# A change to a kernel

A Trainium2 kernel in raw Bass. Each change is traced through the code before it is run; then its result is given, and at the end why.

## The inputs

From the reference program:

~~~python
D_MODEL = 1024
BATCH = 1
SEQ = 256
DEPTH = 1
CHUNK = 64
EPS = 1e-6
LRU_WIDTH = D_MODEL
LRU_HEADS = 8
LRU_HEAD_DIM = LRU_WIDTH // LRU_HEADS
LRU_CONV = 4
LRU_C = 8.0
CONV_WIDTH = D_MODEL
CONV_GROUPS = 8
CONV_K = 3
N_BRANCHES = 2
IN_COLS = 2 * LRU_WIDTH + 3 * CONV_WIDTH + N_BRANCHES * D_MODEL
PEER_HEADS = 8
PEER_NKEYS = 128
PEER_N = PEER_NKEYS * PEER_NKEYS
PEER_DKEY = 256
PEER_HALF = PEER_DKEY // 2
PEER_TOPK = 16
PEER_BLOCK = 128
DEPTH_2 = 2
N_MIXERS = 4
ROPE_THETA = 500000.0
Q_BLOCK = 128
LN_EPS = 1e-5
RMS_EPS = 1e-6
MAX_POS_OFFSET = 4096
DIFF_HEADS = 8
DIFF_HEAD_DIM = 64
FOX_HEADS = 16
FOX_HEAD_DIM = 64
MLA_HEADS = 16
MLA_NOPE = 64
MLA_ROPE = 32
MLA_V = 64
MLA_Q_RANK = 384
MLA_KV_RANK = 256
MOBA_HEADS = 16
MOBA_HEAD_DIM = 64
MOBA_BLOCK = 256
MOBA_TOPK = 3
MOBA_Q_CHUNK = 32
PARTIAL_ROT = 64 // 4
D_FF = 2816
CONV_WIDTH_2 = 3
DEEPNORM_ALPHA = (2 * DEPTH_2) ** 0.25
DEEPNORM_BETA = (8 * DEPTH_2) ** -0.25
_drawn_inputs = setup_inputs
def setup_inputs(seed=0):
    out = dict(first_inputs(seed))
    for name, value in second_inputs(seed + 1).items():
        if name != "x":
            out[name + "_2"] = value
    return out
def setup_inputs(seed=0):
    import zlib
    import numpy as np
    out = dict(_drawn_inputs(seed))
    spreads = {}
    factors = {'b_a': 37.703,
     'b_x': 25.341,
     'diff_lambda_q2_2': 8.0,
     'diff_lambda_k2_2': 8.0,
     'diff_subln_g_2': 86.277,
     'ffn_conv_b_2': 8.0,
     'diff_lambda_q1_2': 64.0,
     'diff_lambda_k1_2': 8.0}
    for name, (base, spread) in spreads.items():
        noise = np.random.default_rng([zlib.crc32(name.encode()), seed]).standard_normal(out[name].shape)
        drawn = base * np.exp(spread * noise) if base else spread * noise
        out[name] = __import__('jax').numpy.asarray(drawn.astype(out[name].dtype))
    for name, factor in factors.items():
        out[name] = (out[name] * factor).astype(out[name].dtype)
    return out
~~~

## The kernel

This version passes the check below. Parts that the changes do not touch are left out, as marked.

~~~python
import math
from contextlib import ExitStack
import numpy as np
import concourse.bass as bass
from concourse import mybir
F32 = mybir.dt.float32
F32R = mybir.dt.float32r
I32 = mybir.dt.int32
U32 = mybir.dt.uint32
ALU = mybir.AluOpType
ACT = mybir.ActivationFunctionType
AX = mybir.AxisListType
SEQ, D = 256, 1024
PARTS = 128
TB = SEQ // PARTS
KC = D // PARTS
HALF = 512
EPS_RMS, EPS_LN = 1e-6, 1e-5
MIX_GROUPS = 7
HEADS, NKEYS, TOPK = 8, 128, 16
D_FF = 2816
FF_CHUNKS = D_FF // PARTS
ALPHA = 4 ** 0.25
LAMBDA_INIT = 0.8 - 0.6 * math.exp(0.0)
SCALE = 64 ** -0.5
MASKED = -1e30
GELU_C, GELU_A = math.sqrt(2.0 / math.pi), 0.044715
TWO_PI_PARTS = (6.28125, 0.0019350051879882812, 3.019916050561733e-07)
ROUND = 1.5 * 2.0 ** 23
G1, CA, CAB, BA, BX, LAM, CB, G2, SP4, NSP4, HBA, HBX = 0, 1, 5, 6, 7, 8, 9, 12, 13, 14, 15, 16
NP = 17
IDENT, PERM, IOTA, FREQ, HSEL = 0, 128, 256, 384, 385
NCONST = 401
EARLY_OF_ROUND = (3, 4, 4, 9)
EARLY = sum(EARLY_OF_ROUND)
LATE = NKEYS - EARLY
ARENA = 32768
class Chain:
    def __init__(self, eng, sem):
        self.eng, self.sem, self.base, self.n = eng, sem, 0, 0
        self.it, self.per = None, 0
    def enter(self, it, per, rounds_before=0):
        self.it, self.per = it, per
        self.start, self.first = self.base + self.n, rounds_before
        self.base, self.n = self.start, 0
    def leave(self, rounds):
        assert self.n == self.per, (self.n, self.per)
        self.base, self.n, self.it = self.start + rounds * self.per, 0, None
    def step(self, ins):
        ins.then_inc(self.sem, 1)
        self.n += 1
        return ins
    def wait(self):
        if self.it is None:
            self.eng.wait_ge(self.sem, self.base + self.n)
        else:
            self.eng.wait_ge(self.sem, (self.it - self.first) * self.per + (self.base + self.n))
    def link(self, ins):
        self.step(ins)
        self.wait()
STREAM = [("mix", 8 * KC), ("mix_out", KC), ("query", 16), ("expert", NKEYS + LATE),
          ("diff_v", KC), ("diff_qk", 16), ("diff_out", KC), ("ffn0", 3 * FF_CHUNKS),
          ("fox_f", 1), ("fox_v", KC), ("fox_qk", 16), ("fox_out", KC), ("ffn1", 3 * FF_CHUNKS)]
TOTAL = sum(n for _, n in STREAM)
RING = 4
def start_of(phase):
    count = 0
    for name, n in STREAM:
        if name == phase:
            return count
        count += n
    raise KeyError(phase)
class Piece:
    def __init__(self, phase, k, it=0, per=0):
        assert per % RING == 0 or isinstance(it, int)
        self.n = (start_of(phase) if phase else 0) + k
        self.it, self.per = it, per
        if isinstance(it, int):
            self.n, self.it, self.per = self.n + it * per, 0, 0
    @property
    def slot(self):
        return self.n % RING
    @property
    def before(self):
        return self.n // RING if isinstance(self.it, int) else self.it * (self.per // RING) + self.n // RING
    @property
    def count(self):
        return self.n // RING + 1 if isinstance(self.it, int) else self.it * (self.per // RING) + (self.n // RING + 1)
    @property
    def loads(self):
        return 16 * self.count if isinstance(self.it, int) else self.it * (16 * self.per // RING) + 16 * (self.n // RING + 1)
    def later(self, k):
        p = Piece(None, 0)
        p.n, p.it, p.per = self.n + k, self.it, self.per
        return p
def piece_u(j, it=0):
    return Piece("expert", j if j < 3 else 2 * j - 2, it, 8)
def piece_v(j, it=0):
    return Piece("expert", 2 * j + 3, it, 8) if j < LATE - 3 else Piece("expert", j + LATE, it, 4)
def piece_gate(l, n, it=0):
    return Piece(f"ffn{l}", 3 * n - 1 if n else 0, it, 12)
def piece_up(l, n, it=0):
    return Piece(f"ffn{l}", 3 * n if n else 1, it, 12)
def piece_out(l, n, it=0):
    return Piece(f"ffn{l}", 3 * n + 4 if n < FF_CHUNKS - 1 else 3 * n + 2, it, 12)
def build(nc, x, w_mix, w_gate, w_out, w_query, keys, u_tab, v_tab, diff_qk, diff_v, diff_out,
# ... lines 107 to 109 left out
    with ctx:
        def sb(name, shape, dt=F32):
            return ctx.enter_context(nc.sbuf_tensor(name, shape, dt))
        def sem(name):
            return ctx.enter_context(nc.semaphore(name))
# ... lines 115 to 128 left out
        ps = ctx.enter_context(nc.psum_tensor("ps", [PARTS, 8 * HALF], F32))
        def bank(b, lo=0, n=HALF):
            return ps[:, b * HALF + lo:b * HALF + lo + n]
        def cols(t, p, lo=0, n=D):
            return t[:, p.slot * D + lo:p.slot * D + lo + n]
        def part(lo, n):
            return arena[:, lo:lo + n]
        def at(t, start, n):
            return t[:, bass.ds(start, n)]
        def chunk_of(t, k):
            return t[:, k * SEQ:(k + 1) * SEQ]
        def weights_of(token, j, j_end):
            return arena[:, :].rearrange("p (j t) -> p j t", t=SEQ)[:, j:j_end, bass.ds(token, 4)].rearrange("p j t -> p t j")
        def coefficients(j, it):
            return coef[j % 2] if j < LATE else at(arena, it * (4 * SEQ) + j * SEQ, SEQ)
        def act_tokens(g):
            return (3,) if g % 2 == 0 else (2, 3)
        def scattered(g):
            return bank(g).rearrange("p (t j) -> p t j", t=4)
        def turned_part(t, n):
            return t[:, :].rearrange("p (c t) -> p c t", c=KC)[:, 4 * (n % 2):4 * (n % 2) + 4, n // 2 * PARTS:(n // 2 + 1) * PARTS]
# ... lines 150 to 171 left out
        M_OUT = 0
# ... lines 173 to 191 left out
        best = part(7744, 64)
        sel = part(7808, 3 * SEQ)
        expsum = part(8576, 32)
        early_u = [part(9216 + D * n, D) for n in range(4)]
# ... lines 196 to 230 left out
        turned_high, xc_high, merged_high, coef_high = (
            sem(n) for n in ("turned_high", "xc_high", "merged_high", "coef_high"))
        xc_low, merged_low, coef_low = (sem(n) for n in ("xc_low", "merged_low", "coef_low"))
        dve_steps, act_steps = sem("dve_steps"), sem("act_steps")
        pool_ready = sem("pool_ready")
# ... lines 236 to 244 left out
        q_ready, score_done, sc_ready, sc_used = (sem(n) for n in ("q_ready", "score_done", "sc_ready", "sc_used"))
        shifted_ready, exp_ready, sel_ready, sel_turned, chosen_ready = (
            sem(n) for n in ("shifted_ready", "exp_ready", "sel_ready", "sel_turned", "chosen_ready"))
        one_hots_ready, act_one_hots_ready = sem("one_hots_ready"), sem("act_one_hots_ready")
        distance_ready, scat_done, w_written = sem("distance_ready"), sem("scat_done"), sem("w_written")
        gelu_ready, coef_ready = sem("gelu_ready"), sem("coef_ready")
        xf_ready, early_done, early_gelu, early_weighed = (
            sem(n) for n in ("xf_ready", "early_done", "early_gelu", "early_weighed"))
        early_loaded = [sem(f"early_loaded{n}") for n in range(4)]
        angle_ready, rope_ready, lamdot_ready, lamexp_ready = (
# ... lines 255 to 264 left out
        def rounds(eng, n, body):
            body(0)
            with eng.Fori(1, n) as it:
                body(it)
        def opening(it):
            return isinstance(it, int) and it == 0
        def following(it, e):
            return (it, 1) if e == 0 else (it + 1, 0)
        GROUP_BANKS = (4, 0, 1, 4)
        def two_left(it):
            return not (isinstance(it, int) and it == HEADS // 2 - 1)
        def all_pairs(eng, body, n=4, chain=None, steps=0):
            body(0, 0)
            body(0, 1)
            with eng.Fori(1, n - 1) as it:
                if chain:
                    chain.enter(it, steps, 1)
                body(it, 0)
                body(it, 1)
            if chain:
                chain.leave(n - 2)
            body(n - 1, 0)
            body(n - 1, 1, last=True)
        def expert_steps(eng, step):
            step(0, 0)
            with eng.Fori(0, (LATE - 4) // 4) as it:
                for j in range(1, 5):
                    step(j, it)
            step(LATE - 3, 0)
            with eng.Fori(0, EARLY // 4) as it:
                for j in range(LATE - 2, LATE + 2):
                    step(j, it)
            for j in range(NKEYS - 2, NKEYS):
                step(j, 0)
        def ffn_steps(eng, step, chain=None, steps=0):
            step(0, 0)
            with eng.Fori(0, 4) as it:
                if chain:
                    chain.enter(it, 4 * steps)
                for n in range(1, 5):
                    step(n, it)
            if chain:
                chain.leave(4)
            for n in range(17, FF_CHUNKS):
                step(n, 0)
        @block.sync
        def _(sp):
            def load(p, src, n=D):
                if not (isinstance(p.before, int) and p.before == 0):
                    sp.wait_ge(slot_low[p.slot], p.before)
                sp.dma_start(cols(raw, p, 0, n), src).then_inc(slot_loaded[p.slot], 16)
            def pick(t, i):
                return t[i] if isinstance(i, int) else t[bass.ds(i, 1)].rearrange("o p n -> (o p) n")
            def mix_round(c):
                for g in range(MIX_GROUPS):
                    if opening(c) and g == 2:
                        sp.dma_start(params[:, :], params_in).then_inc(small_loaded, 16)
                        sp.dma_start(lambdas, lambdas_in.partition_broadcast(PARTS)).then_inc(small_loaded, 16)
                        sp.dma_start(subln[:, :], subln_in.partition_broadcast(PARTS)).then_inc(small_loaded, 16)
                    load(Piece("mix", g, c, 8), pick(w_mix[g], c))
                load(Piece("mix", 7, c, 8), pick(w_gate, c), 2 * PARTS)
            sp.dma_start(h_tok[:, D:2 * D], x[:, 1, :]).then_inc(x_loaded[1], 16)
            rounds(sp, KC, mix_round)
            sp.dma_start(ffn_params[:, :], ffn_params_in).then_inc(ffn_params_loaded, 16)
            sp.dma_start(keysT, keys).then_inc(keys_loaded, 16)
            for k in range(KC):
                load(Piece("mix_out", k), w_out[k])
            p = 0
            for it, early in enumerate(EARLY_OF_ROUND):
                for q in range(4 * it, 4 * it + 4):
                    load(Piece("query", q), w_query[q])
                if it == 3:
                    for j in range(3):
                        load(piece_u(j), u_tab[j])
                if it == 0:
                    sp.wait_ge(merged_ready, KC)
                for p in range(p, p + early):
                    if p >= 4:
                        sp.wait_ge(early_done, p - 3)
                    sp.dma_start(early_u[p % 4], u_tab[LATE + p]).then_inc(early_loaded[p % 4], 16)
                p += 1
                if it == 0:
                    sp.wait_ge(h_ready, TB)
                    sp.dma_start(h_saved, h_tok[:, :]).then_inc(h_kept, 16)
            def expert_step(j, it):
                if j == NKEYS - 2:
                    sp.wait_ge(coef_low, LATE)
                    sp.wait_ge(h_kept, 16)
                    sp.dma_start(h_back, h_saved).then_inc(h_back_loaded, 16)
                    sp.dma_start(rope[:, 0:SEQ].bitcast(I32), positions_in.partition_broadcast(PARTS)).then_inc(pos_loaded, 16)
                    sp.dma_start(mask, mask_in).then_inc(mask_loaded, 16)
                load(piece_v(j, it), pick(v_tab, it * 4 + j))
                if j < LATE - 3:
                    load(piece_u(j + 3, it), pick(u_tab, it * 4 + (j + 3)))
                if opening(it) and j == 0:
                    sp.wait_ge(one_hots_ready, SEQ // 4)
                    sp.wait_ge(act_one_hots_ready, SEQ // 4)
            expert_steps(sp, expert_step)
            def attention_weights(kind, v_src, qk_src, out_src):
                if kind == "fox":
                    load(Piece("fox_f", 0), fox_f)
                for k in range(KC):
                    load(Piece(f"{kind}_v", k), v_src[k])
                with sp.Fori(0, 4) as it:
                    for n in range(4):
                        load(Piece(f"{kind}_qk", n, it, 4), pick(qk_src, it * 4 + n))
                for k in range(KC):
                    load(Piece(f"{kind}_out", k), out_src[k])
            def ffn_weights(l):
                def step(n, it):
                    if n < FF_CHUNKS - 1:
                        load(piece_gate(l, n + 1, it), pick(ffn_in[l], it * 8 + (2 * n + 2)))
                        load(piece_up(l, n + 1, it), pick(ffn_in[l], it * 8 + (2 * n + 3)))
                    load(piece_out(l, n, it), pick(ffn_out[l], it * 4 + n))
                load(piece_gate(l, 0), ffn_in[l][0])
                load(piece_up(l, 0), ffn_in[l][1])
                ffn_steps(sp, step)
            attention_weights("diff", diff_v, diff_qk, diff_out)
            ffn_weights(0)
            attention_weights("fox", fox_v, fox_qk, fox_out)
            ffn_weights(1)
            for b in range(TB):
                sp.wait_ge(normed, 6 * TB + b + 1)
                sp.dma_start(out[:, b, :], h_tok[:, b * D:(b + 1) * D]).then_inc(stored, 16)
            sp.wait_ge(stored, 16 * TB)
        @block.gpsimd
        def _(pool):
            pool.memset(stats[:, :], -0.5).then_inc(pool_ready, 1)
            def inverse_roots(first, last):
                for n in range(TB * first, TB * last):
                    b = slice(n % TB, n % TB + 1)
                    pool.wait_ge(var_ready, n + 1)
                    pool.tensor_tensor(rstd[:, b], var[:, b], halfpow[:, b], ALU.pow).then_inc(rstd_ready, 1)
            pool.wait_ge(pool_ready, 1)
            inverse_roots(0, 3)
            pool.memset(ones256, 1.0).then_inc(pool_ready, 1)
            s = att_sems[0]
            with pool.Fori(0, HEADS) as it:
                pool.wait_ge(s["ovar_ready"], it + 1)
                pool.tensor_tensor(orstd, ovar, halfpow2, ALU.pow).then_inc(s["orstd_ready"], 1)
            inverse_roots(3, 4)
            pool.memset(bias_rows, 0.0).then_inc(pool_ready, 1)
            inverse_roots(4, 7)
        @block.scalar
        def _(a):
            chain = Chain(a, act_steps)
            a.dma_start(h_tok[:, 0:D], x[:, 0, :]).then_inc(x_loaded[0], 16)
            a.dma_start(consts[:, :], consts_in).then_inc(consts_loaded, 16)
            def load_rows(first, n):
                for r in range(n):
                    a.dma_start(rows[:, r * D:(r + 1) * D], rows_in[first + r:first + r + 1, :].partition_broadcast(PARTS)
                                ).then_inc(rows_loaded, 16)
            def sum_squares(k, centred):
                for b in range(TB):
                    if k >= 1:
                        a.wait_ge(h_ready, TB * (k - 1) + b + 1)
                    else:
                        a.wait_ge(x_loaded[b], 16)
                    bias = negmean[:, b:b + 1] if centred else 0.0
                    squares_of_h = tmp if k < 2 else part(15360, TB * D)
                    a.activation(squares_of_h[:, b * D:(b + 1) * D], h_tok[:, b * D:(b + 1) * D], ACT.Square,
                                 bias=bias, accum_out=sumsq[:, b:b + 1]).then_inc(sumsq_ready, 1)
            def take_high(p, n=D):
                a.wait_ge(slot_loaded[p.slot], p.loads)
                if not (isinstance(p.before, int) and p.before == 0):
                    a.wait_ge(slot_done[p.slot], p.before)
                a.activation(cols(high, p, 0, n), cols(raw, p, 0, n), ACT.Copy).then_inc(slot_high[p.slot], 1)
            def ahead(p, n=D):
                if p.n + RING < TOTAL:
                    take_high(p.later(RING), n)
            def evacuate_turned(k, gain=None):
                for n in range(4):
                    a.wait_ge(turned, 4 * k + n + 1)
                    if gain is None:
                        ins = a.activation(turned_part(xh, n), bank(n).rearrange("p (c t) -> p c t", c=4), ACT.Copy)
                    else:
                        for i in range(4):
                            c = 4 * (n % 2) + i
                            ins = a.activation(turned_part(xh, n)[:, i], bank(n, i * PARTS, PARTS), ACT.Copy,
                                               scale=params[:, c * NP + gain:c * NP + gain + 1])
                    ins.then_inc(turned_high, 1)
# ... lines 446 to 453 left out
            a.wait_ge(lam_neg, 1)
            a.activation(part(mx + 4200, KC), part(mx + 4200, KC), ACT.Exp, scale=-1.0).then_inc(lam_exp, 1)
            a.wait_ge(lamdot_ready, 1)
            a.activation(lam2, lam2, ACT.Exp).then_inc(lamexp_ready, 1)
            def take_root(n):
                a.wait_ge(m_ready, n)
                a.activation(root, msq, ACT.Sqrt, scale=0.25).then_inc(root_ready, 1)
            def merged_high_part(c):
                a.wait_ge(merged_ready, c + 1)
                a.activation(chunk_of(xh, c), part(M_OUT + c * SEQ, SEQ), ACT.Copy).then_inc(merged_high, 1)
            def mix_round(c, last=False):
                later = not opening(c)
                piece = [Piece("mix", g, c, 8) for g in range(8)]
                for g in range(3):
                    ahead(piece[g])
                if later:
                    take_root(c)
                    a.wait_ge(cv_done, c)
                a.activation(vb_sb, bank(1, 0, SEQ), ACT.Copy).then_inc(vb_ready, 1)
                a.wait_ge(xc_ready, c + 1)
                if later:
                    a.wait_ge(slot_done[3], piece[7].later(-8).count)
                a.activation(chunk_of(yh, 0), xc, ACT.Copy).then_inc(xc_high, 1)
                ahead(piece[3], 2 * PARTS)
                ahead(piece[4])
                if later:
                    a.wait_ge(ga_used, c)
                a.activation(sq, bank(3, 0, SEQ), ACT.Square).then_inc(sq_ready, 1)
                ahead(piece[5])
                a.wait_ge(inner_ready, c + 1)
                a.activation(tg, inner, ACT.Tanh, scale=GELU_C).then_inc(tg_ready, 1)
                ahead(piece[6])
                if later:
                    a.wait_ge(tm_used, c)
                a.activation(tm, bank(4), ACT.Tanh, scale=0.5).then_inc(tm_ready, 1)
                if last:
                    for k in range(KC - 1):
                        merged_high_part(k)
                ahead(piece[7])
                a.wait_ge(pst_ready, c + 1)
                if later:
                    a.wait_ge(merged_ready, c)
                a.activation(tr, bank(5, 0, SEQ), ACT.Tanh, scale=0.5, bias=pst[:, HBA:HBA + 1])
                a.activation(ti, bank(5, SEQ, SEQ), ACT.Tanh, scale=0.5, bias=pst[:, HBX:HBX + 1]).then_inc(ri_ready, 1)
                a.wait_ge(ri_ready, c + 1)
                a.activation(tt, tr, ACT.Tanh, scale=pst[:, SP4:SP4 + 1], bias=pst[:, SP4:SP4 + 1]).then_inc(tt_ready, 1)
                a.activation(decay, tr, ACT.Exp, scale=pst[:, NSP4:NSP4 + 1],
                             bias=pst[:, NSP4:NSP4 + 1]).then_inc(decay_ready, 1)
            mix_round(0)
            with a.Fori(1, KC - 1) as it:
                mix_round(it)
            mix_round(KC - 1, last=True)
            take_root(KC)
            merged_high_part(KC - 1)
            for c in range(KC):
                ahead(Piece("mix_out", c))
            sum_squares(1, False)
            evacuate_turned(1, G2)
            early = 0
            for it in range(4):
                for q in range(4):
                    p = Piece("query", 4 * it + q)
                    a.wait_ge(slot_done[p.slot], p.count)
                    if it >= 1:
                        a.wait_ge(score_done, it)
                    a.activation(qs[:, q * SEQ:(q + 1) * SEQ], bank(4 + q, 0, SEQ), ACT.Copy).then_inc(q_ready, 1)
                    if 4 * it + q < 15:
                        ahead(p)
                a.wait_ge(score_done, it + 1)
                if it >= 2:
                    a.wait_ge(sc_used, it - 1)
                for b in range(TB):
                    ins = a.activation(sc[it % 2][:, b * HALF:(b + 1) * HALF], bank(2 * (it % 2) + b), ACT.Copy)
                ins.then_inc(sc_ready, 1)
                for early in range(early, early + EARLY_OF_ROUND[it]):
                    a.wait_ge(early_done, early + 1)
                    a.activation(part((LATE + early) * SEQ, SEQ), bank(4 + early % 4, 0, SEQ), ACT.Gelu_apprx_tanh
                                 ).then_inc(early_gelu, 1)
                early += 1
            a.wait_ge(shifted_ready, 1)
            a.activation(sel[:, 0:SEQ], sel[:, 0:SEQ], ACT.Exp).then_inc(exp_ready, 1)
            v0, u0 = piece_v(0), piece_u(0)
            take_high(v0)
            ahead(u0)
            for b in range(2):
                a.wait_ge(sel_turned, b + 1)
                n = (2 - b) * SEQ
                a.activation(chosen[:, b * HALF:b * HALF + n], bank(b, 0, n), ACT.Copy).then_inc(chosen_ready, 1)
            a.activation(minus_weight, bank(0, 0, SEQ), ACT.Copy, scale=-1.0).then_inc(chosen_ready, 1)
            a.wait_ge(chosen_ready, 3)
            def distances(token, g):
                for u in act_tokens(g):
                    ins = a.activation(distance[2 * (g % 2) + u - 2], iota, ACT.Abs, scale=-1.0,
                                       bias=at(chosen, token + (2 * SEQ + u), 1))
                ins.then_inc(distance_ready, 1)
            def act_one_hots(token, g, n):
                a.wait_ge(distance_ready, n)
                for u in act_tokens(g):
                    ins = a.activation(one_hot_w[g % 2][:, u * PARTS:(u + 1) * PARTS], distance[2 * (g % 2) + u - 2], ACT.Relu,
                                       scale=at(minus_weight, token + u, 1), bias=at(chosen, token + u, 1))
                ins.then_inc(act_one_hots_ready, 1)
            def scatter_round(it, last=False):
                for g in range(4):
                    if not (last and g >= 2):
                        distances(it * 16 + (4 * g + 8), g)
                    a.wait_ge(scat_done, it * 4 + (g + 1))
                    a.activation(weights_of(it * 16 + 4 * g, 0, LATE), scattered(g)[:, :, 0:LATE], ACT.Copy).then_inc(w_written, 1)
                    if not (last and g >= 2):
                        act_one_hots(it * 16 + (4 * g + 8), g, it * 4 + (g + 3))
            a.wait_ge(h_kept, 16)
            for g in range(2):
                distances(4 * g, g)
                act_one_hots(4 * g, g, g + 1)
            with a.Fori(0, SEQ // 16 - 1) as it:
                scatter_round(it)
            scatter_round(SEQ // 16 - 1, last=True)
            def gelu_block(j, it=0, first=False):
                p = piece_u(j, it)
                a.wait_ge(slot_done[p.slot], p.count)
                if not first:
                    a.wait_ge(coef_low, it * 4 + (j - 1))
                a.activation(coef[j % 2], bank(4 + j % 4, 0, SEQ), ACT.Gelu_apprx_tanh).then_inc(gelu_ready, 1)
            def coef_high_part(j, it=0, first=False):
                if j < LATE:
                    a.wait_ge(coef_ready, it * 4 + (j + 1))
                if not first:
                    p = piece_v(j - 2, it)
                    a.wait_ge(slot_done[p.slot], p.count)
                a.activation(chunk_of(yh, j % 2), coefficients(j, it), ACT.Copy).then_inc(coef_high, 1)
            def expert_step(j, it):
                if j + 2 < LATE:
                    gelu_block(j + 2, it)
                if j < LATE - 2:
                    ahead(piece_v(j, it))
                if j + 2 < NKEYS:
                    coef_high_part(j + 2, it)
                if j >= LATE - 2:
                    ahead(piece_v(j, it))
                if j + 3 < LATE:
                    ahead(piece_u(j + 3, it))
            a.wait_ge(scat_done, SEQ // 4)
            gelu_block(0, first=True)
            gelu_block(1, first=True)
            coef_high_part(0, first=True)
            coef_high_part(1, first=True)
            for j in (1, 2):
                ahead(piece_u(j))
            expert_steps(a, expert_step)
            load_rows(0, 1)
            a.dma_start(fbias[0:16, :], forget_bias_in).then_inc(bias_loaded, 16)
            sum_squares(2, False)
            evacuate_turned(2)
            load_rows(1, 2)
            a.wait_ge(angle_ready, 1)
            a.activation(rope, angles, ACT.Sin).then_inc(rope_ready, 1)
            def turned_group_high(k, g):
                a.wait_ge(turned, 4 * k + g + 1)
                a.activation(xh[:, g * HALF:(g + 1) * HALF], bank(GROUP_BANKS[g]), ACT.Copy).then_inc(turned_high, 1)
            def attention(kind, s, k_turn):
                if kind == "fox":
                    ahead(Piece("fox_f", 0))
                    a.wait_ge(fz_ready, 1)
                    a.activation(fz_e, fz_e, ACT.Exp, scale=-1.0).then_inc(fexp_ready, 1)
                for k in range(KC):
                    ahead(Piece(f"{kind}_v", k))
# ... lines 619 to 621 left out
                def qk_out(it, e):
                    k_piece = Piece(f"{kind}_qk", 2 * e + 1, it, 4)
                    a.wait_ge(slot_done[k_piece.slot], k_piece.count)
                    if not opening(it):
                        a.wait_ge(s["rope_done" if kind == "diff" else "scores_done"], it * 2 + (e - 1))
                    a.activation(qk[e], bank(4), ACT.Copy).then_inc(s["qk_ready"], 1)
                def exponentials(it, e):
                    a.wait_ge(s["max_ready"], it * 2 + (e + 1))
                    for m in range(4):
                        ins = a.activation(pr[:, m * SEQ:(m + 1) * SEQ], sm[:, m * SEQ:(m + 1) * SEQ], ACT.Exp,
                                           scale=SCALE, bias=nb4[:, m:m + 1], accum_out=l4[:, m:m + 1])
                    ins.then_inc(s["probs_ready"], 1)
# ... lines 634 to 677 left out
                def hidden(n, it=0, first=False):
                    ahead(piece_gate(l, n, it))
                    a.wait_ge(s["conv_ready"], it * 4 + (n + 1))
                    a.activation(act[n % 2], conv[n % 2], ACT.Silu).then_inc(s["silu_ready"], 1)
                    ahead(piece_up(l, n, it))
                    a.wait_ge(s["hid_ready"], it * 4 + (n + 1))
                    if not first:
                        p = piece_out(l, n - 2, it)
                        a.wait_ge(slot_done[p.slot], p.count)
                    a.activation(chunk_of(yh, n % 2), hid[n % 2], ACT.Copy).then_inc(s["hid_high"], 1)
                def step(n, it):
                    if n + 1 < FF_CHUNKS:
                        hidden(n + 1, it, first=(opening(it) and n == 0))
                    ahead(piece_out(l, n, it))
# ... lines 692 to 701 left out
            attention("fox", att_sems[1], 6)
            sum_squares(5, True)
            evacuate_turned(7)
            load_rows(7, 2)
            ffn(1)
            sum_squares(6, True)
        @block.tensor
        def _(pe):
            def turn(k, src, norm=None):
                for n in range(4):
                    t = n // 2
                    if norm is not None:
                        pe.wait_ge(normed, TB * norm + t + 1)
                    for i in range(4):
                        c = 4 * (n % 2) + i
                        ins = pe.transpose(bank(n, i * PARTS, PARTS), src[:, t * D + c * PARTS:t * D + (c + 1) * PARTS], ident)
                    ins.then_inc(turned, 1)
            def products(dst, left, right, start, stop):
                pe.matmul(dst, left[1], right[0], start=start, stop=False)
                pe.matmul(dst, left[0], right[1], start=False, stop=False)
                return pe.matmul(dst, left[0], right[0], start=False, stop=stop)
            def project_in(p, dst):
                pe.wait_ge(slot_low[p.slot], p.count)
                for k in range(KC):
                    ins = products(dst, (cols(high, p, k * PARTS, PARTS), cols(low, p, k * PARTS, PARTS)),
                                   (chunk_of(xh, k), chunk_of(xl, k)), k == 0, k == KC - 1)
                ins.then_inc(slot_done[p.slot], 1)
            def project_out(p, src_high, src_low, k, first, last, norm_next=False):
                pe.wait_ge(slot_low[p.slot], p.count)
                for t in range(TB):
                    xs = slice(k * SEQ + t * PARTS, k * SEQ + (t + 1) * PARTS)
                    for half in range(2):
                        pe.matmul(bank(2 * t + half), src_low[:, xs], cols(high, p, half * HALF, HALF), start=first, stop=False)
                    for half in range(2):
                        pe.matmul(bank(2 * t + half), src_high[:, xs], cols(low, p, half * HALF, HALF), start=False, stop=False)
                    for half in range(2):
                        ins = pe.matmul(bank(2 * t + half), src_high[:, xs], cols(high, p, half * HALF, HALF), start=False, stop=last)
                    if norm_next and last and t == 0:
                        ins.then_inc(first_tile_done, 1)
                ins.then_inc(slot_done[p.slot], 1)
            pe.wait_ge(consts_loaded, 16)
            turn(0, tmp, 0)
            pe.wait_ge(xT_ready, 4)
            def mix_round(c):
                later = not isinstance(c, int)
                dsts = [(bank(0, 0, SEQ), xc_ready), (bank(1, 0, SEQ), cv_done), (bank(1, SEQ, SEQ), None),
                        (bank(2, 0, SEQ), bb_used), (bank(3, 0, SEQ), ga_used), (bank(4, 0, SEQ), tm_ready),
                        (bank(4, SEQ, SEQ), None)]
                for g, (dst, free) in enumerate(dsts):
                    if later and free is not None:
                        pe.wait_ge(free, c)
                    project_in(Piece("mix", g, c, 8), dst)
                gate = Piece("mix", 7, c, 8)
                pe.wait_ge(xc_low, c + 1)
                pe.wait_ge(slot_low[gate.slot], gate.count)
                if later:
                    pe.wait_ge(ri_ready, c)
                for n in range(2):
                    ins = products(bank(5, n * SEQ, SEQ), (cols(high, gate, n * PARTS, PARTS), cols(low, gate, n * PARTS, PARTS)),
                                   (chunk_of(yh, 0), chunk_of(yl, 0)), True, True)
                ins.then_inc(slot_done[gate.slot], 1)
            rounds(pe, KC, mix_round)
            for k in range(KC):
                pe.wait_ge(merged_low, k + 1)
                project_out(Piece("mix_out", k), xh, xl, k, k == 0, k == KC - 1, norm_next=True)
            turn(1, tmp, 1)
            pe.wait_ge(xT_ready, 8)
            pe.wait_ge(keys_loaded, 16)
            early = 0
            for it in range(4):
                for q in range(4):
                    if it >= 1:
                        pe.wait_ge(early_gelu, early)
                    project_in(Piece("query", 4 * it + q), bank(4 + q, 0, SEQ))
                if it >= 2:
                    pe.wait_ge(sc_ready, it - 1)
                for q in range(4):
                    pe.wait_ge(q_ready, 4 * it + q + 1)
                    for t in range(TB):
                        ins = pe.matmul(bank(2 * (it % 2) + t, q * PARTS, PARTS),
                                        qs[:, q * SEQ + t * PARTS:q * SEQ + (t + 1) * PARTS],
                                        keysT[:, (4 * it + q) * PARTS:(4 * it + q + 1) * PARTS], start=True, stop=True)
                ins.then_inc(score_done, 1)
                if it == 0:
                    pe.wait_ge(xf_ready, 1)
                for early in range(early, early + EARLY_OF_ROUND[it]):
                    pe.wait_ge(early_loaded[early % 4], 16 * (early // 4 + 1))
                    if early >= 4:
                        pe.wait_ge(early_gelu, early - 3)
                    for k in range(KC):
                        ins = pe.matmul(bank(4 + early % 4, 0, SEQ), early_u[early % 4][:, k * PARTS:(k + 1) * PARTS],
                                        chunk_of(xf, k), start=(k == 0), stop=(k == KC - 1))
                    ins.then_inc(early_done, 1)
                early += 1
            for j in range(3):
                if j == 0:
                    pe.wait_ge(early_gelu, EARLY)
                project_in(piece_u(j), bank(4 + j, 0, SEQ))
            pe.wait_ge(sel_ready, 1)
            for n in range(3):
                for t in range(TB):
                    ins = pe.transpose(bank(n // 2, (n % 2) * SEQ + t * PARTS, PARTS),
                                       sel[:, n * SEQ + t * PARTS:n * SEQ + (t + 1) * PARTS], ident)
                if n != 0:
                    ins.then_inc(sel_turned, 1)
            def scatter_round(it):
                for g in range(4):
                    pe.wait_ge(one_hots_ready, it * 4 + (g + 1))
                    pe.wait_ge(act_one_hots_ready, it * 4 + (g + 1))
                    if not opening(it):
                        pe.wait_ge(early_weighed, it * 4 + (g - 3))
                    for u in range(4):
                        ins = pe.matmul(bank(g, u * PARTS, PARTS), one_hot[g % 2][:, u * PARTS:(u + 1) * PARTS],
                                        one_hot_w[g % 2][:, u * PARTS:(u + 1) * PARTS], start=True, stop=True)
                    ins.then_inc(scat_done, 1)
            rounds(pe, SEQ // 16, scatter_round)
            def expert_step(j, it):
                pe.wait_ge(coef_low, it * 4 + (j + 1))
                project_out(piece_v(j, it), chunk_of(yh, j % 2), chunk_of(yl, j % 2), 0,
                            first=(opening(it) and j == 0), last=(j == NKEYS - 1), norm_next=True)
                if j + 3 < LATE:
                    if not (opening(it) and j == 0):
                        pe.wait_ge(gelu_ready, it * 4 + j)
                    project_in(piece_u(j + 3, it), bank(4 + (j + 3) % 4, 0, SEQ))
            pe.wait_ge(early_weighed, SEQ // 4)
            expert_steps(pe, expert_step)
            turn(2, h_tok, 2)
            def attention(kind, s, k_turn):
                pe.wait_ge(xT_ready, 4 * k_turn)
                if kind == "fox":
                    project_in(Piece("fox_f", 0), bank(7, 0, SEQ))
                for k in range(KC):
                    project_out(Piece(f"{kind}_v", k), xh, xl, k, k == 0, k == KC - 1)
                def project(it, e, n):
                    project_in(Piece(f"{kind}_qk", 2 * e + n, it, 4), bank(4, n * SEQ, SEQ))
                def rotate(it, e):
                    pe.wait_ge(s["qk_ready"], it * 2 + (e + 1))
                    pe.matmul(bank(5), perm, qk[e], start=True, stop=True).then_inc(s["rotated"], 1)
                def scores(it, e):
                    src = (qkr if kind == "diff" else qk)[e]
                    pe.wait_ge(s["rope_done" if kind == "diff" else "qk_ready"], it * 2 + (e + 1))
                    if not opening(it):
                        pe.wait_ge(s["max_ready"], it * 2 + (e - 1))
                    elif e == 0:
                        pe.wait_ge(s["v_ready"], 1)
                        if kind == "fox":
                            pe.wait_ge(bias_ready, 1)
                    for t in range(TB):
                        if kind == "fox":
                            for m in range(2):
                                pe.matmul(bank(2 * e + m, t * SEQ, SEQ), ones,
                                          at(bias_rows, it * 4 * SEQ + (2 * e + m) * SEQ, SEQ), start=True, stop=False)
                        for m in range(2):
                            ins = pe.matmul(bank(2 * e + m, t * SEQ, SEQ), src[64 * m:64 * m + 64, t * PARTS:(t + 1) * PARTS],
                                            src[64 * m:64 * m + 64, SEQ:2 * SEQ], start=(kind == "diff"), stop=True)
                    ins.then_inc(s["scores_done"], 1)
                def turn_group(g):
                    pe.wait_ge(s["o_ready"], 2 * g + 2)
                    for i in range(2):
                        for t in range(TB):
                            lo = t * D + (2 * g + i) * PARTS
                            ins = pe.transpose(bank(GROUP_BANKS[g], i * SEQ + t * PARTS, PARTS), o_tok[:, lo:lo + PARTS], ident)
                    ins.then_inc(turned, 1)
                def output(k):
                    project_out(Piece(f"{kind}_out", k), xh, xl, k, k == 0, k == KC - 1, norm_next=True)
                def pair(it, e, last=False):
                    n1 = it * 2 + (e + 1)
                    if not last and kind == "diff":
                        rotate(*following(it, e))
                    if two_left(it):
                        pe.wait_ge(s["qk_ready"], it * 2 + (e + 2))
                        project(it + 1, e, 0)
                    if not last:
                        scores(*following(it, e))
                    if kind == "diff":
                        pe.wait_ge(s["mixed_ready"], n1)
                        for n, (t, k) in enumerate(((0, 0), (1, 0), (1, 1))):
                            ins = pe.transpose(bank(6, n * PARTS, PARTS), att[:, t * SEQ + k * PARTS:t * SEQ + (k + 1) * PARTS], ident)
# ... lines 880 to 931 left out
            def ffn(l, k_turn):
# ... lines 933 to 935 left out
                def gate_and_up(n, it=0):
                    project_in(piece_gate(l, n, it), bank(4 + 2 * (n % 2), 0, SEQ))
                    project_in(piece_up(l, n, it), bank(5 + 2 * (n % 2), 0, SEQ))
                def step(n, it):
                    if n + 1 < FF_CHUNKS:
                        if not (opening(it) and n == 0):
                            pe.wait_ge(s["hid_ready"], it * 4 + n)
                        gate_and_up(n + 1, it)
                    pe.wait_ge(s["hid_low"], it * 4 + (n + 1))
                    project_out(piece_out(l, n, it), chunk_of(yh, n % 2), chunk_of(yl, n % 2), 0,
                                first=(opening(it) and n == 0), last=(n == FF_CHUNKS - 1), norm_next=True)
# ... lines 947 to 954 left out
        def _(v):
            chain = Chain(v, dve_steps)
            link = chain.link
            def take_low(p, n=D):
                v.wait_ge(slot_high[p.slot], p.count)
                v.tensor_tensor(cols(low, p, 0, n), cols(raw, p, 0, n), cols(high, p, 0, n).bitcast(F32), ALU.subtract
                                ).then_inc(slot_low[p.slot], 1)
            def ahead(p, n=D):
                if p.n + RING < TOTAL:
                    take_low(p.later(RING), n)
            def low_of(dst, src, src_high):
                return v.tensor_tensor(dst, src, src_high.bitcast(F32), ALU.subtract)
# ... lines 967 to 978 left out
            def log1p_of_exp(dst, e, t):
                z, z2 = t
                link(v.tensor_scalar(z, e, 2.0, None, ALU.add))
                link(v.reciprocal(z, z))
                link(v.tensor_tensor(z, z, e, ALU.mult))
                link(v.tensor_tensor(z2, z, z, ALU.mult))
                link(v.tensor_scalar(dst, z2, 1.0 / 15.0, None, ALU.mult))
                for n in (13, 11, 9, 7, 5, 3):
                    link(v.scalar_tensor_tensor(out=dst, in0=dst, scalar=1.0 / n, in1=z2, op0=ALU.add, op1=ALU.mult))
                link(v.scalar_tensor_tensor(out=dst, in0=dst, scalar=1.0, in1=z, op0=ALU.add, op1=ALU.mult))
                link(v.tensor_scalar(dst, dst, 2.0, None, ALU.mult))
            def variance(k, b, eps):
                v.wait_ge(sumsq_ready, TB * k + b + 1)
                v.tensor_scalar(var[:, b:b + 1], sumsq[:, b:b + 1], 1.0 / D, eps, ALU.mult, ALU.add).then_inc(var_ready, 1)
            def tile(t, b):
                return t[:, b * D:(b + 1) * D]
            def rms(k):
                for b in range(TB):
                    variance(k, b, EPS_RMS)
                for b in range(TB):
                    v.wait_ge(rstd_ready, TB * k + b + 1)
                    v.tensor_scalar(tile(tmp, b), tile(h_tok, b), rstd[:, b:b + 1], None, ALU.mult).then_inc(normed, 1)
            def wait_for_tile(k, b, last):
                if b == 0:
                    v.wait_ge(first_tile_done, k)
                else:
                    v.wait_ge(slot_done[last.slot], last.count)
# ... lines 1006 to 1057 left out
            def finish(c, n):
                v.wait_ge(root_ready, n)
                v.wait_ge(decay_ready, n)
                link(v.tensor_tensor(ix, ix, root, ALU.mult))
                link(v.tensor_tensor_scan(msq, decay, ix, 0.0, ALU.mult, ALU.add))
                link(v.tensor_tensor(gate_a, gate_a, msq, ALU.mult))
                v.scalar_tensor_tensor(out=at(arena, c, SEQ), in0=gate_a, scalar=0.5, in1=gate_b,
                                       op0=ALU.mult, op1=ALU.add).then_inc(merged_ready, 1)
            def merged_low_part(c):
                v.wait_ge(merged_high, c + 1)
                low_of(chunk_of(xl, c), part(M_OUT + c * SEQ, SEQ), chunk_of(xh, c)).then_inc(merged_low, 1)
# ... lines 1069 to 1151 left out
            for it in range(4):
# ... lines 1153 to 1156 left out
                def scores(b, q):
                    return sc[it % 2][:, b * HALF + q * PARTS:b * HALF + (q + 1) * PARTS]
                def places(t, b, q, n):
                    return t[:, (b * 4 + q) * 16 + 8 * n:(b * 4 + q) * 16 + 8 * n + 8]
# ... lines 1161 to 1182 left out
                def cd(t, m):
                    return t[:, m * 256:(m + 1) * 256]
                def bp(t, m, n):
                    return t[:, m * 16 + 8 * n:m * 16 + 8 * n + 8]
# ... lines 1187 to 1200 left out
                heads = slice(32 * it, 32 * it + 32)
                sel3 = sel.rearrange("p (n b k) -> p n b k", n=3, b=TB)
                def chosen_of(n):
                    return sel3[:, n, :, heads].rearrange("p b (h k) -> p b h k", h=2)
# ... lines 1205 to 1207 left out
                if it == 3:
                    ins.then_inc(shifted_ready, 1)
                for n, (by, op) in enumerate(((4, ALU.logical_shift_right), (15, ALU.bitwise_and))):
                    link(v.tensor_single_scalar(digit, posu, by, op))
# ... lines 1212 to 1220 left out
                    chain.step(ins)
            v.wait_ge(exp_ready, 1)
            w3 = sel[:, 0:SEQ].rearrange("p (g k) -> p g k", k=16)
            s16 = expsum[:, 0:16]
            link(v.tensor_reduce(s16, w3, AX.X, ALU.add))
# ... lines 1226 to 1228 left out
            take_low(piece_v(0))
            ahead(piece_u(0))
            v.wait_ge(chosen_ready, 2)
            v.wait_ge(h_kept, 16)
            weight, sel_i, sel_j = (chosen[:, n * SEQ:(n + 1) * SEQ] for n in range(3))
            iota4 = iota.unsqueeze(1).to_broadcast([PARTS, 4, PARTS])
            def weigh_early(n, token, g):
                v.wait_ge(w_written, n)
                w = weights_of(token, LATE, NKEYS)
                v.tensor_tensor(w, w, scattered(g)[:, :, LATE:], ALU.mult).then_inc(early_weighed, 1)
            def one_hot_round(it):
                for g in range(4):
# ... lines 1241 to 1255 left out
            def weigh(j, it=0):
                v.wait_ge(gelu_ready, it * 4 + (j + 1))
                v.tensor_tensor(coef[j % 2], coef[j % 2], at(arena, it * 4 * SEQ + j * SEQ, SEQ), ALU.mult).then_inc(coef_ready, 1)
            def coef_low_part(j, it=0):
                v.wait_ge(coef_high, it * 4 + (j + 1))
                low_of(chunk_of(yl, j % 2), coefficients(j, it), chunk_of(yh, j % 2)).then_inc(coef_low, 1)
            def expert_step(j, it):
                if j + 2 < LATE:
                    weigh(j + 2, it)
                if j < LATE - 2:
                    ahead(piece_v(j, it))
                if j + 2 < NKEYS:
                    coef_low_part(j + 2, it)
                if LATE - 2 <= j < NKEYS - 1:
                    ahead(piece_v(j, it))
                if j + 3 < LATE:
                    ahead(piece_u(j + 3, it))
            weigh(0)
            weigh(1)
            coef_low_part(0)
            coef_low_part(1)
            for j in (1, 2):
                ahead(piece_u(j))
            expert_steps(v, expert_step)
            last = piece_v(NKEYS - 1)
# ... lines 1281 to 1339 left out
                def turned_group_low(g):
                    v.wait_ge(turned_high, 4 * k_turn + g + 1)
                    cs = slice(g * HALF, (g + 1) * HALF)
                    low_of(xl[:, cs], bank(GROUP_BANKS[g]), xh[:, cs]).then_inc(xT_ready, 1)
                def rotary(it, e):
                    v.wait_ge(s["rotated"], it * 2 + (e + 1))
                    if not opening(it):
                        v.wait_ge(s["scores_done"], it * 2 + (e - 1))
                    three = lambda t: t.rearrange("p (n t) -> p n t", n=2)
                    v.tensor_tensor(three(rot), three(bank(5)), rope2[1], ALU.mult)
                    link(v.tensor_tensor(three(qkr[e]), three(qk[e]), rope2[0], ALU.mult))
                    v.tensor_tensor(qkr[e], qkr[e], rot, ALU.add).then_inc(s["rope_done"], 1)
# ... lines 1352 to 1368 left out
                def maxima(it, e):
                    v.wait_ge(s["scores_done"], it * 2 + (e + 1))
                    for m in range(2):
                        ins = v.tensor_tensor(sm[:, m * HALF:(m + 1) * HALF], bank(2 * e + m), mask, ALU.add)
                    link(ins)
                    link(v.tensor_reduce(mx4, sm.rearrange("p (m k) -> p m k", m=4), AX.X, ALU.max))
                    v.tensor_scalar(nb4, mx4, -SCALE, None, ALU.mult).then_inc(s["max_ready"], 1)
# ... lines 1376 to 1450 left out
                def step(n, it):
                    if n + 1 < FF_CHUNKS:
                        hidden(n + 1, it)
                        ahead(piece_out(l, n, it))
# ... lines 1455 to 1471 left out
def _in_pieces(w):
    n = w.shape[1] // PARTS
    return w.reshape(KC, PARTS, n, PARTS).transpose(2, 1, 0, 3).reshape(n, PARTS, D)
def _by_feature(v):
    v = v.reshape(-1, v.shape[-1] // PARTS, PARTS)
    return v.transpose(2, 1, 0)
# ... lines 1478 to 1492 left out
def _causal_mask():
    q, k = np.arange(PARTS)[:, None], np.arange(SEQ)[None]
    return np.concatenate([np.where(k <= q + b * PARTS, 0.0, MASKED) for b in range(TB)], 1).astype(np.float32)
def kernel(**inputs):
# ... lines 1497 to 1510 left out
    def qk_pieces(w):
        p = _in_pieces(w[:, :2 * D])
        return p.reshape(2, 8, PARTS, D).transpose(1, 0, 2, 3).reshape(16, PARTS, D)
# ... lines 1514 to 1547 left out
    args = [nc.dram_tensor(k, v.shape, mybir.dt.from_np(v.dtype), kind="ExternalInput").ap() for k, v in arrays.items()]
    out = nc.dram_tensor("out", (PARTS, TB, D), F32, kind="ExternalOutput").ap()
    h_saved = nc.dram_tensor("h_saved", (PARTS, TB * D), F32, kind="Internal").ap()
# ... lines 1551 to 1555 left out
~~~

## The check

Each version is built for the chip and then run in the instruction-level simulator with its race detector on. The run must end, and the outputs must be finite and agree with the reference within bounds. A version can fail by a data race, a semaphore race, a deadlock, NaN or inf, wrong values, a read of memory that it has not written, or a refusal by the build. The simulator fills memory that was never written with NaN and refuses most reads of bytes that still belong to an earlier tile. The race detector takes semaphore waits and drains, with what follows from them, as order. Queue order serves between TensorE's matmuls and transposes, except in the row-tile case below; on another engine it does not order a compute instruction's write after an earlier compute instruction's read, whatever the distance. It also counts as data races, when nothing orders them, two engines on one PSUM bank and 32-partition quadrant, reads included; two matmuls from different row tiles of one tiling mode into one bank and quadrant; and two Pool instructions in which different Q7 cores both read or both write the same 16 partitions, the cores being counted from each operand's start partition. A wait on an engine's compute instruction covers its earlier compute instructions. Most reads of SBUF or PSUM bytes last written under another tensor's name are refused, padding included.

## Change 1, to the kernel above

~~~diff
--- before.py
+++ after.py
@@ -31,7 +31,7 @@
 NP = 17
 IDENT, PERM, IOTA, FREQ, HSEL = 0, 128, 256, 384, 385
 NCONST = 401
-EARLY_OF_ROUND = (3, 4, 4, 9)
+EARLY_OF_ROUND = (4, 4, 4, 16)
 EARLY = sum(EARLY_OF_ROUND)
 LATE = NKEYS - EARLY
 ARENA = 32768
@@ -348,7 +348,7 @@
                     sp.dma_start(h_saved, h_tok[:, :]).then_inc(h_kept, 16)
             def expert_step(j, it):
                 if j == NKEYS - 2:
-                    sp.wait_ge(coef_low, LATE)
+                    sp.wait_ge(coef_low, LATE + 4)
                     sp.wait_ge(h_kept, 16)
                     sp.dma_start(h_back, h_saved).then_inc(h_back_loaded, 16)
                     sp.dma_start(rope[:, 0:SEQ].bitcast(I32), positions_in.partition_broadcast(PARTS)).then_inc(pos_loaded, 16)
@@ -526,12 +526,13 @@
                     ins = a.activation(sc[it % 2][:, b * HALF:(b + 1) * HALF], bank(2 * (it % 2) + b), ACT.Copy)
                 ins.then_inc(sc_ready, 1)
                 for early in range(early, early + EARLY_OF_ROUND[it]):
+                    if early == EARLY - 4:
+                        a.wait_ge(shifted_ready, 1)
+                        a.activation(sel[:, 0:SEQ], sel[:, 0:SEQ], ACT.Exp).then_inc(exp_ready, 1)
                     a.wait_ge(early_done, early + 1)
                     a.activation(part((LATE + early) * SEQ, SEQ), bank(4 + early % 4, 0, SEQ), ACT.Gelu_apprx_tanh
                                  ).then_inc(early_gelu, 1)
                 early += 1
-            a.wait_ge(shifted_ready, 1)
-            a.activation(sel[:, 0:SEQ], sel[:, 0:SEQ], ACT.Exp).then_inc(exp_ready, 1)
             v0, u0 = piece_v(0), piece_u(0)
             take_high(v0)
             ahead(u0)
@@ -771,7 +772,7 @@
             for it in range(4):
                 for q in range(4):
                     if it >= 1:
-                        pe.wait_ge(early_gelu, early)
+                        pe.wait_ge(early_gelu, early - 4 + q + 1)
                     project_in(Piece("query", 4 * it + q), bank(4 + q, 0, SEQ))
                 if it >= 2:
                     pe.wait_ge(sc_ready, it - 1)
@@ -793,10 +794,8 @@
                                         chunk_of(xf, k), start=(k == 0), stop=(k == KC - 1))
                     ins.then_inc(early_done, 1)
                 early += 1
-            for j in range(3):
-                if j == 0:
-                    pe.wait_ge(early_gelu, EARLY)
-                project_in(piece_u(j), bank(4 + j, 0, SEQ))
+            pe.wait_ge(early_gelu, EARLY)
+            project_in(piece_u(0), bank(4, 0, SEQ))
             pe.wait_ge(sel_ready, 1)
             for n in range(3):
                 for t in range(TB):
@@ -804,6 +803,8 @@
                                        sel[:, n * SEQ + t * PARTS:n * SEQ + (t + 1) * PARTS], ident)
                 if n != 0:
                     ins.then_inc(sel_turned, 1)
+            for j in (1, 2):
+                project_in(piece_u(j), bank(4 + j, 0, SEQ))
             def scatter_round(it):
                 for g in range(4):
                     pe.wait_ge(one_hots_ready, it * 4 + (g + 1))
~~~

### Trace

1. The diff, hunk by hunk.
 - `EARLY_OF_ROUND` becomes (4, 4, 4, 16). EARLY goes from 20 to 28 and LATE from 108 to 100. This moves arena columns, the `expert` piece count, every `piece_v`/`piece_u` boundary, the loop trips and the early/late coefficient split.
 - SP: the wait before the `h_back`, `rope` and `mask` loads becomes `coef_low >= LATE + 4`, which is 104 (it was 108).
 - ACT: the Exp over `sel[:, 0:SEQ]` moves from after the early gelus to before the gelu of index EARLY - 4 = 24.
 - PE: the query wait becomes `early_gelu >= early - 4 + q + 1`, on banks 4 to 7.
 - PE: `piece_u(0)` still goes to bank 4 after `early_gelu >= 28`. `piece_u(1)` and `piece_u(2)` move behind the `sel` transposes, on banks 5 and 6.

2. Stream arithmetic. The expert phase starts at 64 + 8 + 16 = 88, which is slot 0. Its length is 128 + 100 = 228, also a multiple of 4, so later phases keep slot alignment. Pieces: u0, u1, u2 = 0, 1, 2; v0 = 3; u3 = 4; v1 = 5. At the top, v96 = 195, u99 = 196, v97 = 97 + 100 = 197 and v127 = 227. There is no gap and no duplicate.

3. Trips of `expert_steps`. The first is j = 0. Then (100 - 4)//4 = 24 trips of four cover 1 to 96, followed by j = 97. Then 28//4 = 7 trips cover 98 to 125, and last come 126 and 127. Inside the second loop `it * 4 + (j + 1)` gives 99 at entry and 126 at its last j, so counts stay continuous. Step 97 treats j + 2 = 99 as late, in `coef[1]`; step 98 takes coefficient 100 from `arena`. The split matches `weights_of(..., 0, LATE)` and `weights_of(token, LATE, NKEYS)`.

4. Does SP load in the order of the stream? Step 96 loads v96 (195) then u99 (196). Step 97 loads v97 (197), and 98 onward load only v. DVE and ACT `ahead` calls follow the same boundaries through `j + 3 < LATE` and `j < LATE - 2`. At j = 97 `ahead(v97)` takes 201 = v101. The ring holds.

5. Early loads. SP runs p = 0..3, 4..7, 8..11, 12..27. For p >= 4, `wait_ge(early_done, p - 3)` means early p - 4 has been multiplied, so the buffer is free. PE waits `16 * (early // 4 + 1)`; for early 27 this is 112, the seventh load of buffer 3. No two loads of one buffer are in flight, so the count cannot be met by the wrong load.

6. `early_u[3]`, arena 12288 to 13312, is now filled in round 0, behind `merged_ready >= KC`. Who else holds it then? In the passing code its first load came in round 1, after `h_ready >= TB` and the waits of query pieces 4 to 7. The mix temporaries finish with the last `merged_ready`, and merged output sits at 0 to 2048. The remaining arena layout is among the omitted lines, so no conflicting user is printed; a residual risk remains.

7. Round 0 on PE: early 3 uses bank 7, which held query 3. PE has waited `q_ready >= 4` in the scores loop, so ACT has read the bank.

8. The query wait. After round 0 `early` is 4. In round 1, q = 0 waits for 1 and q = 3 for 4: bank 4 + q last held early index q, whose gelu is count q + 1. In round 2 the waits are 5 to 8, and in round 3 they are 9 to 12. Each trip starts at a multiple of four, so bank and index agree. Banks differ while ACT reads another one, so PE and ACT do not meet in one bank.

9. Round 3, indices 12 to 27. Early 16 waits `early_gelu >= 13`, so index 12 is evacuated. Early 27 waits for 24, which ACT reaches before the moved Exp. PE can then finish all 28 products while ACT stands at `shifted_ready`.

10. Can the moved Exp deadlock? `shifted_ready` comes from DVE in its it == 3 trip. Its printed input is `sc`, copied with `sc_ready` ahead of all round 3 gelus. ACT's query-phase `ahead` calls up to q = 14 also precede them, and SP issues u0 to u2 before the early loads of that round. DVE needs no gelu above 24 in the printed lines. Some lines of the trip are omitted and are not guessed at.

11. Does Exp race on `sel`? It runs after `shifted_ready`, and DVE reads the weights after `exp_ready >= 1`. The later integer selections go to the other thirds through `sel3[:, n, :, heads]`, as the printed structure indicates. The gelu output starts at column 100 * 256 = 25600, clear of `sel` at 7808 to 8576.

12. The lower edge of the early results moves from 27648 to 25600. Would columns 25600 to 27648 hold query-phase data? Printed residents end at 13312 for `early_u`, and squares at 15360 to 17408 belong to k >= 2. Places of `keysT`, `xf` and the top-k scratch are omitted. This is the largest unseen point.

13. The moved projections. ACT's `ahead(u0)` takes piece 4 in slot 0 and needs u0 done; PE still projects u0 before `sel_ready`. `take_high(v0)` needs slot 3's query 15, done. Neither needs u1 or u2. Their next takers, `for j in (1, 2): ahead(...)`, come after the scatter on ACT and DVE, and PE reaches u1 and u2 before it. No cycle arises.

14. Banks 5 and 6 for u1 and u2: all early gelus are done by `early_gelu >= 28`. ACT's copies into `chosen` and `minus_weight` meanwhile read banks 0 and 1. Gelu blocks 1 and 2 wait `slot_done` for their pieces. Scatter uses banks 0 to 3 after `act_one_hots_ready`, which follows ACT's evacuation of banks 0 and 1.

15. Arena reuse in scatter. ACT's writes follow `scat_done`, after PE has finished its earlier reads of `early_u` and `sel`: the Trainium skill's TensorE page says matmuls start and complete in program order. DVE multiplies the early part after `w_written`, so the two do not read one bank together.

16. SP's `coef_low >= 104` frees arena columns below 104 * 256 = 26624, since coefficient j's low part is computed after its high part. If `h_back`, `rope` and `mask` end at or below 26624, the loads are ordered. Their addresses are omitted. The count is reachable at j = 126, since feeding it needs only loaded pieces.

17. Weighing: counts, slots, banks and the new order all close. What stays open is placement in the omitted layout at 12288, 25600 and 26624. A conflict there could be a data race or give wrong values, but no printed line shows one. The riskiest new access is the early gelu, which reads reused banks and writes lower arena columns; for the query projections the bank side is closed by `pe.wait_ge(early_gelu, early - 4 + q + 1)`. The forecast is a pass.

Verdict before the run: it passes the check (chance of passing: 73 in 100).

### Result

The version passed the check.

## Why change 1 passed

A near version deadlocked:

~~~text
DeadlockException: Deadlock detected!
simulate(): machine quiescent with 32 timeline(s) still parked — deadlock:
  Core 0: ACT waits for SP, SP waits for PE, PE waits for ACT.
  The program has branches, so an instruction said to be still to come may never run.
  Core 0: ACT is stuck at I-1212 (EventSemaphore, just before kernel.py:431): slot_loaded0 (Sem100) is 336 and must be >= 352. SP I-195 (DMACopy, kernel.py:315) woul
~~~

From that version to this one:

~~~diff
--- before.py
+++ after.py
@@ -32,5 +32,5 @@
 IDENT, PERM, IOTA, FREQ, HSEL = 0, 128, 256, 384, 385
 NCONST = 401
-EARLY_OF_ROUND = (4, 4, 5, 7)
+EARLY_OF_ROUND = (4, 4, 4, 16)
 EARLY = sum(EARLY_OF_ROUND)
 LATE = NKEYS - EARLY
@@ -349,5 +349,5 @@
             def expert_step(j, it):
                 if j == NKEYS - 2:
-                    sp.wait_ge(coef_low, LATE)
+                    sp.wait_ge(coef_low, LATE + 4)
                     sp.wait_ge(h_kept, 16)
                     sp.dma_start(h_back, h_saved).then_inc(h_back_loaded, 16)
@@ -527,10 +527,11 @@
                 ins.then_inc(sc_ready, 1)
                 for early in range(early, early + EARLY_OF_ROUND[it]):
+                    if early == EARLY - 4:
+                        a.wait_ge(shifted_ready, 1)
+                        a.activation(sel[:, 0:SEQ], sel[:, 0:SEQ], ACT.Exp).then_inc(exp_ready, 1)
                     a.wait_ge(early_done, early + 1)
                     a.activation(part((LATE + early) * SEQ, SEQ), bank(4 + early % 4, 0, SEQ), ACT.Gelu_apprx_tanh
                                  ).then_inc(early_gelu, 1)
                 early += 1
-            a.wait_ge(shifted_ready, 1)
-            a.activation(sel[:, 0:SEQ], sel[:, 0:SEQ], ACT.Exp).then_inc(exp_ready, 1)
             v0, u0 = piece_v(0), piece_u(0)
             take_high(v0)
@@ -772,5 +773,5 @@
                 for q in range(4):
                     if it >= 1:
-                        pe.wait_ge(early_gelu, early)
+                        pe.wait_ge(early_gelu, early - 4 + q + 1)
                     project_in(Piece("query", 4 * it + q), bank(4 + q, 0, SEQ))
                 if it >= 2:
@@ -794,8 +795,6 @@
                     ins.then_inc(early_done, 1)
                 early += 1
-            for j in range(3):
-                if j == 0:
-                    pe.wait_ge(early_gelu, EARLY)
-                project_in(piece_u(j), bank(4 + j, 0, SEQ))
+            pe.wait_ge(early_gelu, EARLY)
+            project_in(piece_u(0), bank(4, 0, SEQ))
             pe.wait_ge(sel_ready, 1)
             for n in range(3):
@@ -805,4 +804,6 @@
                 if n != 0:
                     ins.then_inc(sel_turned, 1)
+            for j in (1, 2):
+                project_in(piece_u(j), bank(4 + j, 0, SEQ))
             def scatter_round(it):
                 for g in range(4):
~~~

The riskiest change is the early schedule, because SP issues early loads and query loads from one queue. In rounds 1 and 2, ACT's `ahead(p)` after each `q_ready` needs the next round's query pieces. SP loads those only after this round's early loads, each held by `sp.wait_ge(early_done, p - 3)`.

The near version's (4, 4, 5, 7) makes round 2 cover p = 8 to 12, and p = 12 needs `early_done` 9. PE gives only 8 in rounds 0 and 1. Its ninth follows the round 2 scores, which need `q_ready` 10 and up from ACT. ACT stands in `ahead` of query 8 (piece 80), waiting for piece 84: 16 * (84 // 4 + 1) = 352, with 336 present. That is the message's ACT, SP, PE cycle; the exact PE and SP waits are likely.

With (4, 4, 4, 16), round 1 ends at p = 7 and needs 4; round 2 ends at p = 11 and needs 8. Both counts come from earlier rounds. Round 3 may run long because SP loads u0 to u2 (88 to 90) before its early loads, and ACT's `ahead` stops at query 14 (`4 * it + q < 15`). The moved Exp precedes gelu 24, while PE's early 27 needs only 24 gelus. The rule comes from the code's in-order waits; the message confirms the cycle.

On a chip. No chip run of this version is shown, and a pass in the simulator leaves that open.

The trace in hindsight. The forecast was right. Steps 9 and 10 close round 3, including SP's order of u0 to u2 before its early loads. Step 5 tests `early_done, p - 3` only for buffer reuse. No step checks whether that wait can be met in rounds 1 and 2, where the near version hangs, so the pass was reached without closing that risk. Steps 6, 12 and 16 left arena placement open because layout lines are left out. The result settles those doubts for the simulator's check: no conflict was reported at 12288, 25600 or 26624. Step 10 also rested partly on left-out DVE lines, and the pass shows that no cycle arose there.

To carry over. When work is redistributed over rounds and one DMA queue carries both throttled loads and the next round's pieces, check for each round that the last throttle count is already supplied before the engine that needs those pieces blocks.
